# A change to a kernel

A Trainium2 kernel in Tile. Each change is traced through the code before it is run; then its result is given, and at the end why.

## The inputs

From the reference program:

~~~python
D_MODEL = 2048
BATCH = 1
SEQ = 256
DEPTH = 2
DEC_BATCH = 1
DEC_SEQ = 64
PAST_LEN = 512
CHUNK = 64
N_EVEN = (DEPTH + 1) // 2
N_ODD = DEPTH // 2
MLA_HEADS = 8
Q_RANK = 512
KV_RANK = 512
NOPE_DIM = 128
ROPE_DIM = 64
V_DIM = 128
ROPE_THETA = 10000.0
MLA_SCALE = (NOPE_DIM + ROPE_DIM) ** -0.5
MLA_QBLK = 128
MASK_NEG = -1e30
POOL_WINDOWS = (2, 4, 8, 16)
POOL_GROUPS = len(POOL_WINDOWS)
POOL_WIDTH = D_MODEL - MLA_HEADS * V_DIM
POOL_GROUP_DIM = POOL_WIDTH // POOL_GROUPS
POOL_KEEP = max(POOL_WINDOWS) - 1
IN_EVEN = Q_RANK + KV_RANK + ROPE_DIM + POOL_WIDTH
C_HEADS = 16
HEAD_F = 128
HEAD_I = D_MODEL // C_HEADS
C_FDIM = C_HEADS * HEAD_F
C_IDIM = C_HEADS * HEAD_I
IN_ODD = 2 * C_FDIM + 2 * C_IDIM
HGRN_BLK = 32
F_MIN = 1e-30
D_FF = 5632
CONV_W = 3
EPS = 1e-6
kernel_name = "mla_pool_hgrn2_convffn_stream_step"
F32 = jnp.float32
~~~

The reference program's inputs, by name, type and shape:

~~~text
x_prompt: float32 [1, 256, 2048]
x_sample: float32 [1, 64, 2048]
cache_mla_latent: float32 [1, 1, 512, 512]
cache_mla_krope: float32 [1, 1, 512, 64]
state_pool: float32 [1, 1, 15, 1024]
state_hgrn: float32 [1, 1, 16, 128, 128]
state_ffn_conv: float32 [2, 1, 2, 11264]
g_mix: float32 [2, 2048]
g_ffn: float32 [2, 2048]
g_final: float32 [2048]
w_in_a: float32 [1, 2048, 2112]
g_qa: float32 [1, 512]
w_qb: float32 [1, 512, 1536]
g_kva: float32 [1, 512]
w_uk: float32 [1, 512, 8, 128]
w_uv: float32 [1, 512, 8, 128]
w_pool: float32 [1, 4, 256, 256]
pool_scale: float32 [1, 1024]
w_out_a: float32 [1, 2048, 2048]
w_in_c: float32 [1, 2048, 8192]
lb_param: float32 [1, 2048]
g_onorm: float32 [1, 128]
w_out_c: float32 [1, 2048, 2048]
w_up: float32 [2, 2048, 11264]
conv_w: float32 [2, 3, 11264]
conv_b: float32 [2, 11264]
w_down: float32 [2, 5632, 2048]
~~~

## The kernel

This version passes the check below. Parts that the changes do not touch are left out, as marked.

~~~python
import numpy as np
import concourse.bacc as bacc
import concourse.bass as bass
import concourse.tile as tile
from concourse import mybir
from concourse.bass_utils import run_bass_kernel_spmd
F32 = mybir.dt.float32
F32R = mybir.dt.float32r
U8 = mybir.dt.uint8
AF = mybir.ActivationFunctionType
ALU = mybir.AluOpType
AX = mybir.AxisListType
P = 128
D = 2048
KD = D // P
LP, LS = 256, 64
T = LP + LS
PAST = 512
NKEY = T + PAST
DFF = 5632
MFF = DFF // P
QF = 11
NQ = MFF // QF
HEADS = 8
RD = 64
SCALE = (128 + RD) ** -0.5
CHEADS = 16
EPS = 1e-6
F_MIN = 1e-30
WINDOWS = (2, 4, 8, 16)
KEEP = 15
SUB = 8
CH = 8
RAW = 4
AHEAD = 3
NTILES = 6160
V_MIX, V_FFN, V_FIN, V_QA, V_KVA, V_PS, V_LB, V_ON, V_CNT, NV = 0, 32, 64, 80, 84, 88, 96, 112, 113, 129
LEVELS = (1, 2, 4, 8, 16, 32, 64)
class Trunk:
    def __init__(self, nc, tc, io):
        self.nc, self.tc, self.io = nc, tc, io
        self.order = []
        self.uid = 0
        self.pending = []
        self.bgs = []
        self.next_hi = self.next_lo = 0
    def name(self, s="t"):
        self.uid += 1
        return f"{s}{self.uid}"
    def psum(self):
        return self.ps.tile([P, 512], F32, tag="ps", name=self.name("ps"))
    def quad(self, dt=F32):
        return self.qp.tile([P, 4, T], dt, tag="q", name=self.name("q"))
    def tmp(self, tag, shape, dt=F32, bufs=2, pool=None):
        return (pool or self.tp).tile(shape, dt, tag=tag, bufs=bufs, name=self.name(tag))
    def load_chunk(self, c):
        if c * CH >= NTILES:
            return
        t = self.wp.tile([P, CH, P], F32, tag="raw", bufs=RAW, name=self.name("raw"))
        self.nc.sync.dma_start(t, self.io["w"][c].rearrange("p (t m) -> p t m", t=CH))
        self.raw[c] = t
    def split_hi(self, s):
        per = CH // SUB
        c, o = s // per, (s % per) * SUB
        hi = self.wp.tile([P, SUB, P], F32R, tag="whi", bufs=AHEAD + 1, name=self.name("whi"))
        self.nc.scalar.copy(hi, self.raw[c][:, o:o + SUB])
        self.whl[s] = [hi, None]
    def split_lo(self, s):
        per = CH // SUB
        c, o = s // per, (s % per) * SUB
        lo = self.wp.tile([P, SUB, P], F32R, tag="wlo", bufs=AHEAD + 1, name=self.name("wlo"))
        self.nc.vector.tensor_tensor(lo, self.raw[c][:, o:o + SUB], self.whl[s][0].bitcast(F32), op=ALU.subtract)
        self.whl[s][1] = lo
        if o + SUB == CH:
            del self.raw[c]
            self.load_chunk(c + RAW)
    def start_stream(self):
        self.raw, self.whl = {}, {}
        for c in range(RAW):
            self.load_chunk(c)
    def split_ahead(self, hi, lo):
        last = NTILES // SUB - 1
        while self.next_hi <= min(hi, last):
            self.split_hi(self.next_hi)
            self.next_hi += 1
        while self.next_lo <= min(lo, last):
            self.split_lo(self.next_lo)
            self.next_lo += 1
    def next_w(self, key, k, m):
        n = len(self.order)
        self.order.append((key, k, m))
        s, i = divmod(n, SUB)
        if i == 0:
            self.whl.pop(s - 1, None)
            self.split_ahead(s + AHEAD, s + AHEAD - 1)
        if i == 5:
            self.split_ahead(-1, s + AHEAD)
        hi, lo = self.whl[s]
        self.wpos = hi, lo, i
        return hi[:, i], lo[:, i]
    def next_w2(self, key, k, m):
        self.next_w(key, k, m)
        self.next_w(key, k, m + 1)
        hi, lo, i = self.wpos
        assert i % 2 == 1
        return tuple(t[:, i - 1:i + 1].rearrange("p a m -> p (a m)") for t in (hi, lo))
    def later(self, tiles, fn):
        self.pending.append([tiles, fn])
    def flush(self):
        while self.pending:
            todo, self.pending = self.pending, []
            for _, fn in todo:
                fn()
    def tick(self):
        for e in self.pending:
            e[0] -= 1
        due = [e for e in self.pending if e[0] <= 0]
        if due:
            self.pending = [e for e in self.pending if e[0] > 0]
            for e in due:
                e[1]()
        for e in list(self.bgs):
            e[1] -= 1
            if e[1] <= 0:
                self.step_bg(e)
    def add_bg(self, gen, delay):
        self.bgs.append([gen, delay])
    def step_bg(self, e):
        try:
            e[1] = next(e[0])
        except StopIteration:
            self.bgs.remove(e)
    def drain_bg(self):
        while self.bgs:
            self.step_bg(self.bgs[0])
    def mm(self, acc, key, k, m, xs, first, last):
        wh, wl = self.next_w(key, k, m)
        xh, xl = xs
        t = self.nc.tensor
        t.matmul(acc, wh, xh, start=first, stop=False)
        t.matmul(acc, wh, xl, start=False, stop=False)
        t.matmul(acc, wl, xh, start=False, stop=last)
        self.tick()
    def gemm(self, key, ms, ks, xs, evac, first=1, rest=1, tail=0, on_k=None, before=None):
        groups = [ms[:first]]
        i = first
        while i < len(ms):
            groups.append(ms[i:i + rest])
            i += rest
        for gi, g in enumerate(groups):
            accs = [self.psum()[:, :T] for _ in g]
            if gi == 0 and tail:
                steps = [(j, k) for j in range(len(g)) for k in ks[:-tail]]
                steps += [(j, k) for j in range(len(g)) for k in ks[-tail:]]
            else:
                steps = [(j, k) for k in ks for j in range(len(g))]
            for j, k in steps:
                if gi == 0 and on_k is not None and j == 0:
                    on_k(k)
                self.mm(accs[j], key, k, g[j], xs(k), k == ks[0], k == ks[-1])
            if gi == 0 and before is not None:
                before()
            for j, m in enumerate(g):
                evac(m, accs[j])
    def split_scaled(self, hi, lo, src, g, wait=0):
        self.nc.scalar.activation(hi, src, AF.Copy, scale=g)
        self.soon(wait, lambda: self.nc.vector.scalar_tensor_tensor(
            lo, src, g, hi.bitcast(F32), op0=ALU.mult, op1=ALU.subtract))
    def split_plain(self, hi, lo, src, wait=0):
        self.nc.scalar.copy(hi, src)
        self.soon(wait, lambda: self.nc.vector.tensor_tensor(lo, src, hi.bitcast(F32), op=ALU.subtract))
    def soon(self, wait, fn):
        if wait:
            self.later(wait, fn)
        else:
            fn()
    def new_ssq(self):
        return self.cp.tile([P, T], F32, tag="ssq", bufs=2, name=self.name("ssq"))
    def add_sq(self, ssq, src, first, wait=0):
        nc = self.nc
        if first:
            nc.scalar.activation(ssq, src, AF.Square)
        else:
            sq = self.cp.tile([P, T], F32, tag="sq", bufs=2, name=self.name("sq"))
            nc.scalar.activation(sq, src, AF.Square)
            self.soon(wait, lambda: nc.vector.tensor_add(ssq, ssq, sq))
    def std(self, ssq, n):
        p = self.psum()[:, :T]
        self.nc.tensor.matmul(p, self.ones, ssq, start=True, stop=True)
        std = self.cp.tile([P, T], F32, tag="std", bufs=1, name=self.name("std"))
        self.nc.scalar.activation(std, p, AF.Sqrt, bias=self.eps, scale=1.0 / n)
        return std
    def rstd(self, std, tag="rstd", bufs=2):
        r = self.cp.tile([P, T], F32, tag=tag, bufs=bufs, name=self.name(tag))
        self.nc.vector.reciprocal(r, std)
        return r
    def vec(self, i):
        return self.vecs[:, i:i + 1]
    def xt(self, k):
        return self.x[k // 4][:, k % 4]
    def begin_norm(self, gbase):
        self.xh = [self.quad(F32R) for _ in range(4)]
        self.xl = [self.quad(F32R) for _ in range(4)]
        self.ssq = self.new_ssq()
        self.gbase = gbase
    def prep(self, k, wait=2):
        src = self.xt(k)
        self.split_scaled(self.xh[k // 4][:, k % 4], self.xl[k // 4][:, k % 4], src, self.vec(self.gbase + k), wait)
        self.add_sq(self.ssq, src, k == 0, wait)
    def end_norm(self):
        std = self.std(self.ssq, D)
        def end():
            self.r = self.rstd(std)
        self.later(3, end)
    def spread(self, held, evac, start=4, step=4):
        self.later(start, self.end_norm)
        for i, (m, acc) in enumerate(held):
            self.later(start + 7 + step * i, lambda m=m, acc=acc: evac(m, acc))
    def xs(self, k):
        return self.xh[k // 4][:, k % 4], self.xl[k // 4][:, k % 4]
    def add_x(self, m, acc):
        self.nc.vector.tensor_add(self.xt(m), acc, self.xt(m))
    def run(self):
        nc, tc, io = self.nc, self.tc, self.io
        with (
            tc.tile_pool(name="cp", bufs=1) as self.cp,
            tc.tile_pool(name="wp", bufs=1) as self.wp,
            tc.tile_pool(name="qp", bufs=20) as self.qp,
            tc.tile_pool(name="ps", bufs=8, space=bass.MemoryType.PSUM) as self.ps,
        ):
            cp = self.cp
            self.vecs = cp.tile([P, NV], F32, name="vecs")
            nc.scalar.dma_start(self.vecs, io["vecs"])
            self.x = [self.quad() for _ in range(4)]
            nc.scalar.dma_start(self.x[0], io["x"][0])
            self.start_stream()
            for i in range(1, 4):
                nc.scalar.dma_start(self.x[i], io["x"][i])
            self.mats = cp.tile([P, 3, P], F32, name="mats")
            nc.gpsimd.dma_start(self.mats, io["mats"])
            self.ones, self.ident, self.perm = (self.mats[:, i] for i in range(3))
            self.eps = cp.tile([P, 1], F32, name="eps")
            nc.gpsimd.memset(self.eps, EPS)
            self.layer0()
            self.ffn(0, V_MIX + KD)
            self.layer1()
            self.ffn(1, None)
            self.final()
        assert len(self.order) == NTILES, len(self.order)
    def layer0(self):
        nc, tc, io = self.nc, self.tc, self.io
        with tc.tile_pool(name="l0", bufs=1) as self.tp:
            tp = self.tp
            self.latT = tp.tile([P, 4, NKEY], F32, name="latT")
            self.kpe = tp.tile([P, NKEY], F32, name="kpe")
            self.latn = tp.tile([P, 7, 512], F32, name="latn")
            self.rope = tp.tile([P, 2, T], F32, name="rope")
            for dst, src in (
                (self.rope, io["rope"]), (self.latT[:, :, T:], io["latT"]),
                (self.kpe[:, T:], io["kpe"]),
                (self.latn[LS:, 2], io["latn"][LS:, 0]), (self.latn[:, 3:], io["latn"][:, 1:]),
            ):
                nc.gpsimd.dma_start(dst, src)
            with tc.tile_pool(name="l0a", bufs=1) as self.sp:
                ys = self.project()
                self.flush()
            with tc.tile_pool(name="l0b", bufs=1) as self.sp:
                self.attention(ys)
    def project(self):
        nc, io = self.nc, self.io
        poolst = self.sp.tile([P, 8, KEEP], F32, name="poolst")
        poolout = self.sp.tile([P, 8, 2, KEEP], F32, name="poolout")
        nc.gpsimd.dma_start(poolst, io["poolst"])
        self.split_ahead(0, 0)
        self.begin_norm(V_MIX)
        for k in range(3):
            self.prep(k, 0)
        self.split_ahead(1, 1)
        def on_k(k):
            if k + 3 < KD:
                self.prep(k + 3)
        ckv = self.quad()
        st = {}
        def evac_kv(m, acc):
            if m == 0:
                st["ssq"] = self.new_ssq()
            nc.vector.tensor_tensor(ckv[:, m], acc, self.r, op=ALU.mult)
            self.add_sq(st["ssq"], ckv[:, m], m == 0, 2)
        pre = []
        self.gemm("kv", list(range(4)), list(range(KD)), self.xs, lambda m, acc: pre.append((m, acc)), first=4,
                  on_k=on_k)
        self.spread(pre, evac_kv)
        def evac_rope(m, acc):
            kr = self.tmp("kr", [P, T], bufs=1)
            nc.vector.tensor_tensor(kr, acc, self.r, op=ALU.mult)
            self.later(4, lambda: self.rotate(kr, [(self.kpe[:, :T], slice(0, P))]))
            self.later(8, lambda: nc.gpsimd.dma_start(io["o_kpe"], self.kpe[:RD, :T]))
        self.gemm("rope", [0], list(range(KD)), self.xs, evac_rope)
        def lat_std():
            st["std"] = self.std(st["ssq"], 512)
        def lat_norm():
            rkv = self.rstd(st["std"], tag="rkv", bufs=1)
            for m in range(4):
                nc.vector.scalar_tensor_tensor(
                    self.latT[:, m, :T], ckv[:, m], self.vec(V_KVA + m), rkv, op0=ALU.mult, op1=ALU.mult)
            nc.gpsimd.dma_start(io["o_lat"], self.latT[:, :, :T])
            self.lath, self.latl = self.quad(F32R), self.quad(F32R)
            nc.scalar.copy(self.lath[:, :, :LP], self.latT[:, :, :LP])
            self.later(4, lambda: nc.vector.tensor_tensor(
                self.latl[:, :, :LP], self.latT[:, :, :LP], self.lath[:, :, :LP].bitcast(F32), op=ALU.subtract))
        def lat_tr(i, n):
            p = self.psum()
            for m in range(4):
                nc.tensor.transpose(p[:, m * P:(m + 1) * P], self.latT[:, m, i * P:(i + 1) * P], self.ident)
            nc.scalar.copy(self.latn[:n, i], p[:n])
        self.later(16, lat_std)
        self.later(20, lat_norm)
        for i, n in enumerate((P, P, LS)):
            self.later(40 + 4 * i, lambda i=i, n=n: lat_tr(i, n))
        cq = self.quad()
        sq = {}
        def evac_q(m, acc):
            if m == 0:
                sq["ssq"] = self.new_ssq()
                sq["h"], sq["l"] = self.quad(F32R), self.quad(F32R)
            nc.vector.tensor_tensor(cq[:, m], acc, self.r, op=ALU.mult)
            self.add_sq(sq["ssq"], cq[:, m], m == 0, 2)
            self.split_scaled(sq["h"][:, m], sq["l"][:, m], cq[:, m], self.vec(V_QA + m), 2)
        self.gemm("q", list(range(4)), list(range(KD)), self.xs, evac_q)
        def q_std():
            sq["std"] = self.std(sq["ssq"], 512)
        def q_norm():
            self.rq = self.rstd(sq["std"], tag="rq", bufs=1)
        self.later(8, q_std)
        self.later(11, q_norm)
        self.qn = (sq["h"], sq["l"])
        ph = [self.quad(F32R) for _ in range(2)]
        pl = [self.quad(F32R) for _ in range(2)]
        NE = KEEP + LP + KEEP + LS
        def evac_z(m, acc):
            g = m // 2
            w = WINDOWS[g]
            z = self.tmp("z", [P, NE], pool=self.sp)
            nc.gpsimd.memset(z[:, :KEEP], 0.0)
            nc.gpsimd.tensor_copy(z[:, KEEP + LP:2 * KEEP + LP], poolst[:, m])
            nc.vector.tensor_tensor(z[:, KEEP:KEEP + LP], acc[:, :LP], self.r[:, :LP], op=ALU.mult)
            nc.vector.tensor_tensor(z[:, 2 * KEEP + LP:], acc[:, LP:], self.r[:, LP:], op=ALU.mult)
            nc.gpsimd.tensor_copy(poolout[:, m, 0], z[:, LP:LP + KEEP])
            nc.gpsimd.tensor_copy(poolout[:, m, 1], z[:, NE - KEEP:])
            s, h, lo = z, 1, 0
            while h < w:
                n = self.tmp("zs", [P, NE], pool=self.sp)
                nc.vector.tensor_add(n[:, lo + h:], s[:, lo + h:], s[:, lo:NE - h])
                s, lo, h = n, lo + h, 2 * h
            p = self.tmp("p", [P, T], bufs=1, pool=self.sp)
            for a, b, o in ((KEEP, LP, 0), (2 * KEEP + LP, LS, LP)):
                nc.vector.scalar_tensor_tensor(
                    p[:, o:o + b], s[:, a:a + b], 1.0 / w, z[:, a:a + b], op0=ALU.mult, op1=ALU.subtract)
            e = w - 1
            nc.vector.tensor_tensor(p[:, :e], s[:, KEEP:KEEP + e], self.vecs[:, V_CNT:V_CNT + e], op=ALU.mult)
            nc.vector.tensor_tensor(p[:, :e], p[:, :e], z[:, KEEP:KEEP + e], op=ALU.subtract)
            self.split_plain(ph[m // 4][:, m % 4], pl[m // 4][:, m % 4], p, 2)
            if m == 7:
                nc.gpsimd.dma_start(io["o_pool"], poolout)
        self.gemm("z", list(range(8)), list(range(KD)), self.xs, evac_z)
        yh = [self.quad(F32R) for _ in range(2)]
        yl = [self.quad(F32R) for _ in range(2)]
        def evac_p(m, acc):
            self.split_scaled(yh[m // 4][:, m % 4], yl[m // 4][:, m % 4], acc, self.vec(V_PS + m))
# ... lines 370 to 373 left out
        def ys(k):
            k -= 8
            return yh[k // 4][:, k % 4], yl[k // 4][:, k % 4]
# ... lines 377 to 380 left out
        nc.tensor.matmul(p, self.perm, a, start=True, stop=True)
# ... lines 382 to 385 left out
        for dst, rows in outs:
# ... lines 387 to 391 left out
    def attention(self, yp):
        nc, tc, io = self.nc, self.tc, self.io
        def pool_half(a, b, **kw):
            self.gemm("wo_a", list(range(a, b)), list(range(8, 16)), yp, self.add_x, **kw)
        pool_half(0, 6, first=2, tail=2)
# ... lines 397 to 405 left out
        pt = self.sp.tile([P, 11, P], F32, name="pt")
# ... lines 407 to 411 left out
            def evac_n(m, acc):
                q = self.tmp("qn", [P, T], pool=self.sp)
                nc.vector.tensor_tensor(q, acc, self.rq, op=ALU.mult)
                self.split_plain(qt[:, 0, m % 2], qt[:, 1, m % 2], q)
            def evac_r(m, acc):
                kr = self.tmp("kr", [P, T], bufs=1)
                nc.vector.tensor_tensor(kr, acc, self.rq, op=ALU.mult)
                b = bd[j % 2]
                self.later(5, lambda: self.rotate(
                    kr, [(b[0:64, :, 0:64], slice(0, 64)), (b[64:128, :, 64:128], slice(64, 128))]))
# ... lines 422 to 428 left out
                def evac_l(m, acc, hh=hh):
                    dst = ql[m // 2][:, m % 2, :, hh]
                    src = acc.rearrange("p (c q) -> p c q", q=64)
                    if m % 2:
                        nc.scalar.copy(dst, src)
                    else:
                        nc.vector.tensor_copy(dst, src)
# ... lines 436 to 441 left out
            def norm(u, v, o, n):
                if u == 4:
                    nc.vector.tensor_add(v[:, 4:5], v[:, 4:5], v[:, 5:6])
                nc.vector.reciprocal(v[:, 6:7], v[:, 4:5])
                nc.vector.tensor_scalar_mul(pq[:, o:o + n], pq[:, o:o + n], v[:, 6:7])
# ... lines 447 to 486 left out
        def part_e():
            oq = self.quad(F32R).rearrange("p a t -> p (a t)")[:, :1024].rearrange("p (s c) -> p s c", s=2)
            p = self.psum()
            for r in range(4):
                for kt in range(5):
                    nc.tensor.matmul(p[:, r * P:(r + 1) * P], self.latn[:, 2 + kt, r * P:(r + 1) * P],
                                     pt[:, kt if kt < 4 else 10], start=kt == 0, stop=kt == 4)
            self.split_plain(oq[:, 0], oq[:, 1], p)
            return oq.rearrange("p s (r c) -> p s r c", r=4)
# ... lines 496 to 498 left out
            def three(acc, xh, xl, w, r):
                nc.tensor.matmul(acc, xh, w[0], start=r == 0, stop=False)
                nc.tensor.matmul(acc, xl, w[0], start=False, stop=False)
                nc.tensor.matmul(acc, xh, w[1], start=False, stop=r == 3)
# ... lines 503 to 536 left out
        for j in range(4):
            ql = part_a(j + 1) if j < 3 else None
            if j:
                part_g(j - 1, v)
            part_d(pq)
            if j == 0:
                pool_half(12, KD)
            if j < 3:
                pq = part_b(j + 1, ql)
            oq = part_e()
            v = part_f(j, oq)
        ys = lambda k: (yh[k // 4][:, k % 4], yl[k // 4][:, k % 4])
        accs = [self.psum()[:, :T] for _ in range(4)]
        for k in range(6):
# ... lines 551 to 553 left out
        self.begin_norm(V_FFN)
        def evac(m, acc):
            self.add_x(m, acc)
            self.prep(m)
        acc4 = self.psum()[:, :T]
        for k in range(6):
            self.mm(acc4, "wo_a", k, 4, ys(k), k == 0, False)
        for m in range(4):
            for k in (6, 7):
                self.mm(accs[m], "wo_a", k, m, ys(k), False, k == 7)
            evac(m, accs[m])
        for k in (6, 7):
            self.mm(acc4, "wo_a", k, 4, ys(k), False, k == 7)
        evac(4, acc4)
        self.gemm("wo_a", list(range(5, KD)), list(range(8)), ys, evac)
        self.flush()
    def ffn(self, l, next_g):
        nc, tc, io = self.nc, self.tc, self.io
        with tc.tile_pool(name=f"ffn{l}", bufs=1) as self.tp:
            cw = self.tp.tile([P, 2 * MFF, 6], F32, name=self.name("cw"))
            nc.gpsimd.dma_start(cw, io["conv"][l])
            cs = self.tp.tile([P, 2 * MFF, 2, 2], F32, name=self.name("cs"))
            NE = 4 + T
            held = {}
            def conv(m, acc):
                hx = self.tmp("hx", [P, NE], bufs=4)
                nc.gpsimd.memset(hx[:, 0:2], 0.0)
                nc.gpsimd.tensor_copy(hx[:, 2 + LP:4 + LP], cw[:, m, 4:6])
                nc.vector.tensor_tensor(hx[:, 2:2 + LP], acc[:, :LP], self.r[:, :LP], op=ALU.mult)
                nc.vector.tensor_tensor(hx[:, 4 + LP:], acc[:, LP:], self.r[:, LP:], op=ALU.mult)
                nc.gpsimd.tensor_copy(cs[:, m, 0], hx[:, LP:LP + 2])
                nc.gpsimd.tensor_copy(cs[:, m, 1], hx[:, NE - 2:])
                c = self.tmp("c", [P, NE - 2], bufs=4)
                nc.scalar.activation(c, hx[:, 2:], AF.Identity, bias=cw[:, m, 3:4], scale=cw[:, m, 2:3])
                return hx, c
            def taps(m, hx, c):
                nc.vector.scalar_tensor_tensor(c, hx[:, 1:NE - 1], cw[:, m, 1:2], c, op0=ALU.mult, op1=ALU.add)
                nc.vector.scalar_tensor_tensor(c, hx[:, :NE - 2], cw[:, m, 0:1], c, op0=ALU.mult, op1=ALU.add)
            def evac_up(m, acc):
                hx, c = conv(m, acc)
                def rest_a():
                    taps(m, hx, c)
                    s = self.tmp("sa", [P, NE - 2])
                    nc.scalar.activation(s, c, AF.Silu)
                    held[m] = s
                def rest_b(uh=uh, ul=ul):
                    taps(m, hx, c)
                    s = held.pop(m - MFF)
                    u = self.tmp("u", [P, T])
                    nc.vector.tensor_tensor(u[:, :LP], s[:, :LP], c[:, :LP], op=ALU.mult)
                    nc.vector.tensor_tensor(u[:, LP:], s[:, LP + 2:], c[:, LP + 2:], op=ALU.mult)
                    i = (m - MFF) % QF
                    self.split_plain(uh[i // 4][:, i % 4], ul[i // 4][:, i % 4], u, 2)
                self.later(2, rest_a if m < MFF else rest_b)
            for q in range(NQ):
                uh = [self.quad(F32R) for _ in range(3)]
                ul = [self.quad(F32R) for _ in range(3)]
                ms = [m for j in range(QF) for m in (q * QF + j, MFF + q * QF + j)]
                if q == 0:
                    pre = []
                    def hold(m, acc):
                        pre.append((m, acc))
                    self.gemm(f"up{l}", ms[:4], list(range(KD)), self.xs, hold, first=4)
                    self.spread(pre, evac_up)
                    self.gemm(f"up{l}", ms[4:], list(range(KD)), self.xs, evac_up)
                else:
                    self.gemm(f"up{l}", ms, list(range(KD)), self.xs, evac_up)
                last = q == NQ - 1
                if last:
                    nc.gpsimd.dma_start(io["o_conv"][l], cs)
                    if next_g is not None:
                        self.begin_norm(next_g)
                    else:
                        self.ssq = self.new_ssq()
                def evac_down(m, acc):
                    self.add_x(m, acc)
                    if last:
                        if next_g is not None:
                            self.prep(m)
                        else:
                            self.add_sq(self.ssq, self.xt(m), m == 0)
                us = lambda k, q=q: (uh[(k - q * QF) // 4][:, (k - q * QF) % 4],
                                     ul[(k - q * QF) // 4][:, (k - q * QF) % 4])
                self.gemm(f"down{l}", list(range(KD)), list(range(q * QF, (q + 1) * QF)), us, evac_down,
                          first=2, tail=1)
            self.flush()
    def layer1(self):
        nc, tc, io = self.nc, self.tc, self.io
        with tc.tile_pool(name="l1", bufs=1) as self.tp:
            tp = self.tp
            self.masks = tp.tile([P, 8, P], U8, name="masks")
            t = self.tmp("hs", [P, 8, P], bufs=1)
            nc.gpsimd.dma_start(t, io["masks"])
            nc.gpsimd.tensor_copy(self.masks, t)
            self.qz = tp.tile([P, 2, P], F32, name="qz")
            nc.gpsimd.memset(self.qz, 0.0)
            self.vz = tp.tile([P, 2, P], F32, name="vz")
            nc.gpsimd.memset(self.vz, 0.0)
            lbs = tp.tile([P, 4, CHEADS], F32, name="lbs")
            lb, oml = lbs[:, 0], lbs[:, 1]
            e, rs = lbs[:, 2], lbs[:, 3]
            src = self.vecs[:, V_LB:V_LB + CHEADS]
            nc.vector.tensor_sub(e, src, src)
            nc.scalar.activation(e, e, AF.Exp)
            nc.vector.reciprocal(rs, e)
# ... lines 659 to 661 left out
            nc.vector.tensor_scalar(oml, lb, -1.0, 1.0, op0=ALU.mult, op1=ALU.add)
            self.oh = [self.quad(F32R) for _ in range(4)]
            self.ol = [self.quad(F32R) for _ in range(4)]
            cur = {}
            def evac(i, acc):
                pr, kind, hh = i // 8, i % 8 // 2, i % 2
                d = cur[pr]
                n = ("hf", "hq", "hv", "hg")[kind]
                if not hh:
                    d[n] = self.tmp(n, [P, 2 * T], bufs=2 if kind < 2 else 1)
                t = d[n]
                if not hh:
                    nc.vector.tensor_tensor(t[:, :T], acc, self.r, op=ALU.mult)
                    return
                nc.vector.tensor_tensor(t[:, T + LS:], acc[:, :LP], self.r[:, :LP], op=ALU.mult)
                nc.vector.tensor_tensor(t[:, T:T + LS], acc[:, LP:], self.r[:, LP:], op=ALU.mult)
                if kind == 2:
                    return
                s = self.tmp("hs", [P, 2 * T], bufs=1)
                nc.scalar.activation(s, t, AF.Sigmoid)
                def rest_f():
                    k = d["hk"] = self.tmp("hk", [P, 2 * T], bufs=2)
                    for j in range(2):
                        h, c = 2 * pr + j, slice(j * T, (j + 1) * T)
                        nc.vector.tensor_scalar(s[:, c], s[:, c], oml[:, h:h + 1], lb[:, h:h + 1],
                                                op0=ALU.mult, op1=ALU.add)
                    nc.vector.tensor_scalar_max(t, s, F_MIN)
                    nc.vector.tensor_scalar(k, s, -1.0, 1.0, op0=ALU.mult, op1=ALU.add)
                def rest_qg():
                    nc.vector.tensor_tensor(t, t, s, op=ALU.mult)
                self.later(5, rest_qg if kind else rest_f)
            ks = list(range(KD))
            for pr in range(CHEADS // 2):
                cur[pr] = {}
                ms = [8 * pr + i for i in range(8)]
                if pr == 0:
                    pre = []
                    self.gemm("in_c", ms[:4], ks, self.xs, lambda m, acc: pre.append((m, acc)), first=4)
                    self.spread(pre, evac)
                else:
                    self.gemm("in_c", ms[:4], ks, self.xs, evac)
                self.add_bg(self.hgrn(pr, cur[pr]), 32 if pr == 0 else 11)
                self.gemm("in_c", ms[4:], ks, self.xs, evac)
            ys = lambda k: (self.oh[k // 4][:, k % 4], self.ol[k // 4][:, k % 4])
            self.gemm("wo_c", list(range(KD)), list(range(8)), ys, self.add_x)
            self.drain_bg()
            self.begin_norm(V_FFN + KD)
            def evac2(m, acc):
                self.add_x(m, acc)
                self.prep(m)
            self.gemm("wo_c", list(range(KD)), list(range(8, 16)), ys, evac2)
            self.flush()
    def hgrn(self, pr, d):
        nc, io = self.nc, self.io
        NW = 5
        q, k, f = d["hq"], d["hk"], d["hf"]
        s0 = self.tmp("s0", [P, 2, P], bufs=1)
        nc.gpsimd.dma_start(s0, io["s0"][2 * pr:2 * pr + 2].rearrange("h d v -> d h v"))
        at = self.tmp("at", [P, NW, P], bufs=1)
        nc.gpsimd.memset(at, 0.0)
        def win(t, w):
            return t[:, w * P:(w + 1) * P]
        def five(fn):
            a, b = self.psum(), self.psum()
            for w in range(NW):
                fn(a[:, w * P:(w + 1) * P] if w < 4 else b[:, :P], w)
            return a.rearrange("p (w c) -> p w c", c=P), b[:, :P].rearrange("p (w c) -> p w c", c=P)
        def level(skip=None):
            def one(o, w):
                if w != skip:
                    nc.tensor.matmul(o, win(k, w), win(q, w), start=True, stop=True)
            return five(one)
        def place(i, p, skip=None):
            spans = ((0, 4, 0), (4, 5, 1)) if skip is None else ((0, 2, 0), (3, 4, 0), (4, 5, 1))
            for a, b, j in spans:
                src = p[j][:, a:b] if j == 0 else p[j]
                nc.vector.copy_predicated(at[:, a:b], self.masks[:, i:i + 1].to_broadcast([P, b - a, P]), src)
        def turn(src, name):
            dst = self.tmp(name, [P, NW, P], bufs=1)
            a, b = five(lambda o, w: nc.tensor.transpose(o, win(src, w), self.ident))
            nc.scalar.copy(dst[:, :4], a)
            nc.scalar.copy(dst[:, 4:], b)
            return dst
        p = level()
        yield 2
# ... lines 747 to 750 left out
        for i, hb in enumerate(LEVELS):
            p = level(2 if hb == 64 else None)
            yield 2
            nb = 2 * T // (2 * hb)
            qv, kv = (t.rearrange("p (b two h) -> p b two h", two=2, h=hb) for t in (q, k))
            tv = tot.rearrange("p (b two) -> p b two", two=2)
            for a, b in ((0, 2), (3, 5)) if hb == 64 else ((0, nb),):
                qs, kl = qv[:, a:b, 1], kv[:, a:b, 0]
                nc.vector.tensor_tensor(qs, qs, tv[:, a:b, 0:1].to_broadcast([P, b - a, hb]), op=ALU.mult)
                nc.vector.tensor_tensor(kl, kl, tv[:, a:b, 1:2].to_broadcast([P, b - a, hb]), op=ALU.mult)
            nt = self.tmp(f"tot{hb}", [P, nb], bufs=1)
            nc.vector.tensor_tensor(nt, tv[:, :, 0], tv[:, :, 1], op=ALU.mult)
            place(i + 1, p, 2 if hb == 64 else None)
            if hb == 32:
                ts = nt
            tot = nt
            yield 4
        kt = turn(k, "kt")
        nc.gpsimd.tensor_copy(self.qz[:, 0, :LS], q[:, LP:T])
        nc.gpsimd.tensor_copy(self.qz[:, 1, LS:], q[:, T:T + LS])
        yield 2
        vt = turn(d["hv"], "vt")
        yield 2
        nc.gpsimd.tensor_copy(self.vz[:LS, 0], vt[:LS, 2])
        nc.gpsimd.tensor_copy(self.vz[LS:, 1], vt[LS:, 2])
        yield 4
        sa, sb = self.psum(), self.psum()
# ... lines 778 to 783 left out
        so = self.tmp("so", [P, 2, 2, P], bufs=1)
        nc.scalar.copy(s1, sa[:, :2 * P].rearrange("p (j v) -> p j v", v=P))
        yield 2
        for j in range(2):
            nc.vector.scalar_tensor_tensor(so[:, j, 0], s1[:, j], tot[:, 3 * j + 1:3 * j + 2],
                                           sa[:, (2 + j) * P:(3 + j) * P], op0=ALU.mult, op1=ALU.add)
            nc.vector.scalar_tensor_tensor(so[:, j, 1], s0[:, j], ts[:, 4 + j:5 + j],
                                           sb[:, j * P:(j + 1) * P], op0=ALU.mult, op1=ALU.add)
        nc.gpsimd.dma_start(io["o_hgrn"][2 * pr:2 * pr + 2].rearrange("h d a v -> d h a v"), so)
        yield 3
        def out(o, w):
            nc.tensor.matmul(o, at[:, w], vt[:, w], start=True, stop=w in (0, 3))
            if w in (1, 4):
                nc.tensor.matmul(o, win(q, w), s1[:, w // 3], start=False, stop=True)
            if w == 2:
                for j in range(2):
                    nc.tensor.matmul(o, self.qz[:, j], s0[:, j], start=False, stop=j == 1)
# ... lines 801 to 806 left out
        nc.vector.reduce_sum(st[:, 0, :NW], on, axis=AX.X)
        nc.scalar.activation(st[:, 1, :NW], st[:, 0, :NW], AF.Sqrt, bias=self.eps, scale=1.0 / P)
        yield 5
        nc.vector.reciprocal(st[:, 2, :NW], st[:, 1, :NW])
        for o, a, b in ((oa, 0, 4), (ob, 4, 5)):
            nc.vector.tensor_tensor(on[:, a:b], o, st[:, 2, a:b].unsqueeze(2).to_broadcast([P, b - a, P]), op=ALU.mult)
        yield 5
        ya, yb = five(lambda o, w: nc.tensor.transpose(o, on[:, w], self.ident))
        yield 2
        g = d["hg"].rearrange("p (w c) -> p w c", c=P)
        for y, a, b in ((ya, 0, 4), (yb, 4, 5)):
            nc.vector.scalar_tensor_tensor(g[:, a:b], y, self.vec(V_ON), g[:, a:b], op0=ALU.mult, op1=ALU.mult)
        g = d["hg"]
        parts = []
        for j, (c, o, n) in enumerate(((0, 0, T), (T + LS, 0, LP), (T, LP, LS))):
            h = 2 * pr + (j > 0)
            parts.append((self.oh[h // 4][:, h % 4, o:o + n], self.ol[h // 4][:, h % 4, o:o + n], g[:, c:c + n]))
        for hi, lo, src in parts:
            nc.scalar.copy(hi, src)
        yield 3
        for hi, lo, src in parts:
            nc.vector.tensor_tensor(lo, src, hi.bitcast(F32), op=ALU.subtract)
    def final(self):
        nc, io = self.nc, self.io
        r = self.rstd(self.std(self.ssq, D))
        for i in range(4):
            for j in range(4):
                nc.vector.scalar_tensor_tensor(
                    self.x[i][:, j], self.x[i][:, j], self.vec(V_FIN + 4 * i + j), r, op0=ALU.mult, op1=ALU.mult)
            nc.sync.dma_start(io["o_y"][i], self.x[i])
def constants():
    mats = np.zeros((P, 3, P), np.float32)
    mats[:, 0] = 1.0
    mats[:, 1] = np.eye(P, dtype=np.float32)
    for o in range(P):
        mats[o // 64 * 64 + (o % 64 + 32) % 64, 2, o] = 1.0
    inv = (10000.0 ** (-np.arange(0, RD, 2) / RD)).astype(np.float32)
    pos = np.concatenate([np.arange(LP), PAST + np.arange(LS)]).astype(np.float32)
    ang = (pos[:, None] * inv[None, :]).astype(np.float64)
    c, s = np.cos(ang).astype(np.float32).T, np.sin(ang).astype(np.float32).T
    rope = np.stack([np.concatenate([c, c, c, c]), np.concatenate([-s, s, -s, s])], axis=1)
    a = np.arange(P)
    masks = np.zeros((P, 8, P), np.float32)
    masks[:, 0] = np.eye(P)
    for i, hb in enumerate(LEVELS):
        sb, tb = a[:, None] // hb, a[None, :] // hb
        masks[:, i + 1] = (sb % 2 == 0) & (tb == sb + 1)
    return mats, np.ascontiguousarray(rope), masks
def columns(v):
    return np.asarray(v, np.float32).reshape(-1, P).T
def kernel(x_prompt, x_sample, cache_mla_latent, cache_mla_krope, state_pool, state_hgrn, state_ffn_conv,
           g_mix, g_ffn, g_final, w_in_a, g_qa, w_qb, g_kva, w_uk, w_uv, w_pool, pool_scale, w_out_a,
           w_in_c, lb_param, g_onorm, w_out_c, w_up, conv_w, conv_b, w_down):
    A = np.asarray
    mats, rope, masks = constants()
    xT = np.concatenate([A(x_prompt)[0], A(x_sample)[0]]).T
    cl, ck = A(cache_mla_latent)[0, 0], A(cache_mla_krope)[0, 0]
# ... lines 864 to 869 left out
    mat = {
        "q": wi[:, :512], "kv": wi[:, 512:1024], "rope": np.concatenate([wi[:, 1024:1088]] * 2, axis=1),
        "z": wi[:, 1088:],
        "qb": np.concatenate([wq[:, :, :128].reshape(512, -1), wq[:, :, 128:].reshape(512, -1)], axis=1),
# ... lines 874 to 882 left out
    for l in range(2):
        mat[f"up{l}"], mat[f"down{l}"] = A(w_up)[l], A(w_down)[l]
    vecs = np.concatenate([
        columns(A(g_mix)), columns(A(g_ffn)), columns(g_final), columns(A(g_qa)[0]), columns(A(g_kva)[0]),
        columns(A(pool_scale)[0]), columns(A(lb_param)[0]), columns(A(g_onorm)[0]),
# ... lines 888 to 891 left out
    ins = {
        "x": xT.reshape(4, 4, P, T).transpose(0, 2, 1, 3),
        "vecs": vecs, "mats": mats, "rope": rope, "masks": masks,
        "poolst": sp.T.reshape(8, P, KEEP).transpose(1, 0, 2),
        "latT": cl.T.reshape(4, P, PAST).transpose(1, 0, 2),
        "kpe": np.concatenate([ck.T, ck.T]),
        "latn": latn.reshape(5, P, 512).transpose(1, 0, 2),
        "conv": conv.reshape(2, 6, 2 * MFF, P).transpose(0, 3, 2, 1),
        "s0": A(state_hgrn)[0, 0],
    }
    outs = {
        "o_y": (4, P, 4, T), "o_lat": (P, 4, T), "o_kpe": (RD, T), "o_pool": (P, 8, 2, KEEP),
        "o_conv": (2, P, 2 * MFF, 2, 2), "o_hgrn": (CHEADS, P, 2, P),
    }
    nc = bacc.Bacc("TRN2", target_bir_lowering=False, num_devices=1)
    ins = {n: np.ascontiguousarray(a) for n, a in ins.items()}
    io = {n: nc.dram_tensor(n, a.shape, mybir.dt.from_np(a.dtype), kind="ExternalInput").ap() for n, a in ins.items()}
    io["w"] = nc.dram_tensor("w", (NTILES // CH, P, CH * P), F32, kind="ExternalInput").ap()
    for n, s in outs.items():
        io[n] = nc.dram_tensor(n, s, F32, kind="ExternalOutput").ap()
# ... lines 912 to 926 left out
    C = np.ascontiguousarray
# ... lines 928 to 935 left out
~~~

## The check

Each version is built for the chip and then run in the instruction-level simulator with its race detector on. The run must end, and the outputs must be finite and agree with the reference within bounds. A version can fail by a data race, a semaphore race, a deadlock, NaN or inf, wrong values, a read of memory that it has not written, or a refusal by the build. The simulator fills memory that was never written with NaN and refuses most reads of bytes that still belong to an earlier tile. Tile gives a tile its slot at its first write; tiles of one tag take their slots in the order in which the code first writes them, while other ready work may be reordered; a deadlock over slots is found when the kernel is built.

## Change 1, to the kernel above

~~~diff
--- before.py
+++ after.py
@@ -53,12 +53,18 @@
         return self.qp.tile([P, 4, T], dt, tag="q", name=self.name("q"))
     def tmp(self, tag, shape, dt=F32, bufs=2, pool=None):
         return (pool or self.tp).tile(shape, dt, tag=tag, bufs=bufs, name=self.name(tag))
-    def load_chunk(self, c):
+    def load_chunk(self, c, parts=1):
         if c * CH >= NTILES:
             return
         t = self.wp.tile([P, CH, P], F32, tag="raw", bufs=RAW, name=self.name("raw"))
-        self.nc.sync.dma_start(t, self.io["w"][c].rearrange("p (t m) -> p t m", t=CH))
+        src = self.io["w"][c].rearrange("p (t m) -> p t m", t=CH)
+        n = CH // parts
+        for i in range(parts):
+            self.nc.sync.dma_start(t[:, i * n:(i + 1) * n], src[:, i * n:(i + 1) * n])
         self.raw[c] = t
+    def warm(self, func):
+        t = self.cp.tile([P, 1], F32, tag="warm", bufs=1, name=self.name("warm"))
+        self.nc.scalar.activation(t, self.eps, func)
     def split_hi(self, s):
         per = CH // SUB
         c, o = s // per, (s % per) * SUB
@@ -74,10 +80,6 @@
         if o + SUB == CH:
             del self.raw[c]
             self.load_chunk(c + RAW)
-    def start_stream(self):
-        self.raw, self.whl = {}, {}
-        for c in range(RAW):
-            self.load_chunk(c)
     def split_ahead(self, hi, lo):
         last = NTILES // SUB - 1
         while self.next_hi <= min(hi, last):
@@ -212,7 +214,7 @@
         def end():
             self.r = self.rstd(std)
         self.later(3, end)
-    def spread(self, held, evac, start=4, step=4):
+    def spread(self, held, evac, start=4, step=8):
         self.later(start, self.end_norm)
         for i, (m, acc) in enumerate(held):
             self.later(start + 7 + step * i, lambda m=m, acc=acc: evac(m, acc))
@@ -229,18 +231,23 @@
             tc.tile_pool(name="ps", bufs=8, space=bass.MemoryType.PSUM) as self.ps,
         ):
             cp = self.cp
+            self.eps = cp.tile([P, 1], F32, name="eps")
+            nc.gpsimd.memset(self.eps, EPS)
+            self.warm(AF.Sqrt)
             self.vecs = cp.tile([P, NV], F32, name="vecs")
+            self.x = [self.quad() for _ in range(4)]
+            self.raw, self.whl = {}, {}
             nc.scalar.dma_start(self.vecs, io["vecs"])
-            self.x = [self.quad() for _ in range(4)]
-            nc.scalar.dma_start(self.x[0], io["x"][0])
-            self.start_stream()
+            nc.sync.dma_start(self.x[0][:, 0], io["x"][0, :, 0])
+            self.load_chunk(0, 2)
+            for k in range(1, 4):
+                nc.scalar.dma_start(self.x[0][:, k], io["x"][0, :, k])
             for i in range(1, 4):
+                self.load_chunk(i)
                 nc.scalar.dma_start(self.x[i], io["x"][i])
             self.mats = cp.tile([P, 3, P], F32, name="mats")
-            nc.gpsimd.dma_start(self.mats, io["mats"])
+            nc.sync.dma_start(self.mats, io["mats"])
             self.ones, self.ident, self.perm = (self.mats[:, i] for i in range(3))
-            self.eps = cp.tile([P, 1], F32, name="eps")
-            nc.gpsimd.memset(self.eps, EPS)
             self.layer0()
             self.ffn(0, V_MIX + KD)
             self.layer1()
@@ -255,12 +262,12 @@
             self.kpe = tp.tile([P, NKEY], F32, name="kpe")
             self.latn = tp.tile([P, 7, 512], F32, name="latn")
             self.rope = tp.tile([P, 2, T], F32, name="rope")
-            for dst, src in (
-                (self.rope, io["rope"]), (self.latT[:, :, T:], io["latT"]),
+            nc.sync.dma_start(self.rope, io["rope"])
+            self.misc = (
+                (self.latT[:, :, T:], io["latT"]),
                 (self.kpe[:, T:], io["kpe"]),
                 (self.latn[LS:, 2], io["latn"][LS:, 0]), (self.latn[:, 3:], io["latn"][:, 1:]),
-            ):
-                nc.gpsimd.dma_start(dst, src)
+            )
             with tc.tile_pool(name="l0a", bufs=1) as self.sp:
                 ys = self.project()
                 self.flush()
@@ -270,12 +277,25 @@
         nc, io = self.nc, self.io
         poolst = self.sp.tile([P, 8, KEEP], F32, name="poolst")
         poolout = self.sp.tile([P, 8, 2, KEEP], F32, name="poolout")
-        nc.gpsimd.dma_start(poolst, io["poolst"])
-        self.split_ahead(0, 0)
+        def load_misc():
+            for dst, src in (*self.misc, (poolst, io["poolst"])):
+                nc.sync.dma_start(dst, src)
+        self.later(50, load_misc)
         self.begin_norm(V_MIX)
-        for k in range(3):
+        hi = self.wp.tile([P, SUB, P], F32R, tag="whi", bufs=AHEAD + 1, name="whi_first")
+        lo = self.wp.tile([P, SUB, P], F32R, tag="wlo", bufs=AHEAD + 1, name="wlo_first")
+        raw = self.raw[0]
+        self.whl[0] = [hi, lo]
+        self.next_hi = self.next_lo = 1
+        for k, a in ((0, 0), (1, SUB // 2)):
+            c = slice(a, a + SUB // 2)
+            nc.scalar.copy(hi[:, c], raw[:, c])
             self.prep(k, 0)
+            nc.vector.tensor_tensor(lo[:, c], raw[:, c], hi[:, c].bitcast(F32), op=ALU.subtract)
+        del self.raw[0]
+        self.load_chunk(RAW)
         self.split_ahead(1, 1)
+        self.prep(2, 0)
         def on_k(k):
             if k + 3 < KD:
                 self.prep(k + 3)
@@ -625,6 +645,7 @@
                         self.begin_norm(next_g)
                     else:
                         self.ssq = self.new_ssq()
+                        self.later(40, lambda: self.warm(AF.Sqrt))
                 def evac_down(m, acc):
                     self.add_x(m, acc)
                     if last:
@@ -829,11 +850,19 @@
     def final(self):
         nc, io = self.nc, self.io
         r = self.rstd(self.std(self.ssq, D))
-        for i in range(4):
-            for j in range(4):
-                nc.vector.scalar_tensor_tensor(
-                    self.x[i][:, j], self.x[i][:, j], self.vec(V_FIN + 4 * i + j), r, op0=ALU.mult, op1=ALU.mult)
-            nc.sync.dma_start(io["o_y"][i], self.x[i])
+        for k in range(KD):
+            i, j = divmod(k, 4)
+            nc.vector.scalar_tensor_tensor(
+                self.x[i][:, j], self.x[i][:, j], self.vec(V_FIN + k), r, op0=ALU.mult, op1=ALU.mult)
+            if k == 0:
+                nc.sync.dma_start(io["o_y"][0, :, 0], self.x[0][:, 0])
+            elif k % 2 == 0:
+                eng = nc.scalar if k % 4 == 0 else nc.sync
+                for c in ((k - 1, k),) if j else ((k - 1,), (k,)):
+                    ii, jj = divmod(c[0], 4)
+                    eng.dma_start(io["o_y"][ii, :, jj:jj + len(c)], self.x[ii][:, jj:jj + len(c)])
+            elif k == KD - 1:
+                nc.sync.dma_start(io["o_y"][i, :, j], self.x[i][:, j])
 def constants():
     mats = np.zeros((P, 3, P), np.float32)
     mats[:, 0] = 1.0
~~~

### Trace

1. The hunks in order.
 - `load_chunk` gains `parts`: several DMAs into slices of one "raw" tile.
 - `warm` writes a [P,1] tile of tag "warm" in `cp`, reading `self.eps`.
 - `start_stream` is removed and its work goes into `run`.
 - `spread` default `step` goes from 4 to 8. Its callers are `project`, `ffn` and `layer1`.
 - `run`: `eps` moves to the front, `x[0]` is loaded in four slices, and `mats` goes to the sync queue.
 - `layer0`/`project`: `rope` is loaded first and the other small loads become `self.misc`, issued at tick 50. Stream tile 0 is split in halves.
 - `ffn`: `later(40, ... warm)` in the last quarter of the last layer.
 - `final`: stores in slices on two queues.

2. `load_chunk(0, 2)`: CH=8, n=4, slices 0:4 and 4:8, which cover the tile. Other calls have `parts=1`, slice 0:8. The source slices match in shape. The queue is SP and no cast is made. This closes.

3. `warm`: `activation(t, self.eps, func)` runs on ScalarE over SBUF. `nc.gpsimd.memset(self.eps, EPS)` stands before the first call, so `eps` is written. The tile has no reader, and the second "warm" tile (bufs=1) only waits for the first activation. Closed.

4. `run`: is every slice of `x[0]` loaded? `x[0][:, 0]` goes on sync, and k=1,2,3 on scalar. `load_chunk(0)` and then `load_chunk(1..3)` give four "raw" tiles for RAW=4. `self.raw, self.whl` are created before the first `load_chunk`. `mats` is first read by `std`, which comes later in code. Closed.

5. The first split in `project`: `hi` and `lo` take the first "whi" and "wlo" slots. The loop covers 0:4 with `prep(0, 0)` and 4:8 with `prep(1, 0)`; `prep(2, 0)` follows. `next_hi = next_lo = 1`, then `split_ahead(1, 1)` makes tile 1. `del self.raw[0]` and `load_chunk(4)` match what `split_lo(0)` did. At n=0, `next_w` calls `split_ahead(3, 2)` and finds `whl[0]`. Closed.

6. `load_misc` at tick 50: the kv gemm has 4·16 = 64 ticks, so it is emitted inside it. The past columns of `latT`, `kpe` and `latn` are for attention, and `poolst` is read first in `evac_z`. `lat_tr` writes `latn[:LS, 2]` while the DMA writes `latn[LS:, 2]`, so they are disjoint. `rope` is loaded before `project`. Closed.

7. `spread` with step 8: `later(start + 7 + step * i, ...)` gives ticks 11, 19, 27, 35 instead of 11, 15, 19, 23. Each caller must be timed against what follows it.

8. `project`. Count ticks from the end of the kv gemm. The rope gemm takes ticks 1 to 16. Then `self.later(16, lat_std)` is due at tick 32 and `self.later(20, lat_norm)` at 36. `evac_kv` runs at 11, 19, 27 and 35. Its squares for m=1,2,3 are added by `self.add_sq(st["ssq"], ckv[:, m], m == 0, 2)` two ticks later, at 21, 29 and 37. Does `lat_std` at 32 see all four? It does not: `std` emits its matmul over `ssq` before the m=3 square is added. At step 4 the last add was at 25, before 32.

9. Effect of step 8: `rkv` divides by the root of three of four blocks' sum of squares over 512, so `o_lat` comes out too large by about sqrt(4/3) for blocks of similar size. `ckv[:, 3]` itself is written at 35, before `lat_norm` at 36, so the values are finite. This is a wrong value, noticed only when outputs are compared at the end.

10. `ffn`: `evac_up` for 0, 44, 1, 45 is at 11, 19, 27, 35; the following gemm evacuates m=2 at 16 and m=46 at 32. `held[0]` is set at 13 and popped at 21; `held[2]` set at 18 and popped at 34; `held[1]` set at 29 and popped at 37; `held[3]` set at 50. Could two "sa" slots block? At 29 the third "sa" tile takes the slot whose last reader was emitted at 21. No pop precedes its set. Closed.

11. PSUM banks: the four held accumulators leave at 11, 19, 27, 35, beside the `std` bank and one accumulator per 16 ticks. In `ffn` that is at most six banks of 8. Closed.

12. `layer1`, pr=0: `evac` for i=0..3 at 11, 19, 27, 35. i=1 makes `hf` complete, and `rest_f` at 24 creates `d["hk"]`. i=2 (kind 1, hh=0) at 27 creates `hq` and writes only `t[:, :T]`. i=3 at 35 writes `t[:, T + LS:]` and `t[:, T:T + LS]`, with `rest_qg` at 40.

13. The consumer: `self.add_bg(self.hgrn(pr, cur[pr]), 32 if pr == 0 else 11)` is called right after `spread`. `tick` decrements that delay once per `mm`, so the first step of `hgrn` runs at tick 32. Before its first `yield 2` it does `q, k, f = d["hq"], d["hk"], d["hf"]` and `p = level()`. All three keys exist at 32, so there is no KeyError.

14. `level()` with `skip=None` issues `matmul(o, win(k, w), win(q, w))` for w=0..4, reading `q` columns 0 to 640. Columns 320 to 640 are windows 2 (from its middle), 3 and 4. Who has written `hq[:, 320:640]` by tick 32? The only writer among the printed lines is `evac` i=3, emitted at 35. A dependency follows the order of the code, so the matmuls get no wait on that later write; the later write instead waits for them. At step 4, i=3 was at 23 and `rest_qg` at 28, both before 32.

15. What do those bytes hold? `hq` is the first tile of its tag in pool "l1", which is opened after "l0" and "ffn0" have closed. They are either never written or left from an earlier tile. Both are in the check's list of refused or NaN-filled reads. The left-out lines of `hgrn` come after this `yield`, so they cannot supply the write. Those left out of `layer1` precede `evac`, and `hq` is created inside `evac`.

16. `final`: k=0 stores column 0; k=2 stores (1,2); k=4 stores (3),(4), one per tile; and so on to k=14 with (13,14) and k=15 alone. All 16 columns are stored after their multiply. The `warm` in `ffn(1)` fires within 176 down ticks. Both close.

17. Weighing: step 8 makes the latent normalisation wrong on every schedule, but the values are finite and seen only at the final comparison. Step 14 reads half of `hq` before any write, also on every schedule, and stops the run in layer 1 before any comparison. The forecast is the read of unwritten or stale bytes, with wrong values as the second candidate.

Verdict before the run: it reads memory that it has not written, or goes out of bounds (chance of passing: 2 in 100).

### Result

The version read memory that it had not written, or went out of bounds.

~~~text
RuntimeError: Attempt to read data for sbuf tensor hq1924_13820 (id: 1609) accessed memory that's potentially conflicting with
  - latn_102 (line 263, 
~~~

## Trying a fix

Step 14 found this: the read of `hq1924_13820` (id 1609) before `evac` i=3 writes its second half; the old bytes belong to `latn_102` (line 263), where the message is cut. `step=4` at this caller restores the order; step 8's `lat_std` slip gets the same.

~~~diff
--- before.py
+++ after.py
@@ -310,5 +310,5 @@
         self.gemm("kv", list(range(4)), list(range(KD)), self.xs, lambda m, acc: pre.append((m, acc)), first=4,
                   on_k=on_k)
-        self.spread(pre, evac_kv)
+        self.spread(pre, evac_kv, step=4)
         def evac_rope(m, acc):
             kr = self.tmp("kr", [P, T], bufs=1)
@@ -719,5 +719,5 @@
                     pre = []
                     self.gemm("in_c", ms[:4], ks, self.xs, lambda m, acc: pre.append((m, acc)), first=4)
-                    self.spread(pre, evac)
+                    self.spread(pre, evac, step=4)
                 else:
                     self.gemm("in_c", ms[:4], ks, self.xs, evac)
~~~

With `step=4`, `evac` i=3 runs at tick 23 and `rest_qg` at 28, before `hgrn` at 32; the last `ssq` add runs at 25, before `lat_std` at 32. Both callers regain the passing version's order, so tile slots and PSUM banks gain no new load there. `ffn` keeps step 8 and closes in steps 10 and 11. The remaining risk is a fault in the later layers or in the sliced stores of `final`, which the stop hid. Chance of passing: 93 in 100.

The patched version passed the check.

The run confirms that the patched version ends with agreeing outputs; it was not run on a chip. The patch cures the early `hq` read: all four evacuations and `rest_qg` are traced before `hgrn` starts. It gives up the wider spacing in `project` and `layer1` and keeps it in `ffn`. Raising the delay of 32 in `add_bg` past tick 40 was another place for the `hq` read; no run tried it. No run tested the `project` hunk alone, so the runs do not show that it is needed; only the count of ticks does.

## Why change 1 failed

Tile orders accesses as the code traces them: a read traced before a write does not wait for it. That is how Tile traces accesses; the refusal of an earlier tile's bytes is stated in the check. Before the change, `step=4` put the last evacuation and its gating ahead of `hgrn`. A chip would be harmed too (not run): by the code, the matmul takes stale bytes and ungated values.

The trace in hindsight. The forecast was right; steps 12 to 14 decided it. Step 14 is false in "The only writer among the printed lines is `evac` i=3": `rest_qg` also writes all of `hq`, at 40, and `hgrn` later scales parts of it. Both are traced after the first `level()`, so the conclusion holds. It also missed that columns 0 to 320 were read before gating. The result settles step 15's choice: an earlier tile's bytes. Step 6 is false in saying that the past columns of `latT` are for attention: `lat_tr` with i=2, in `project`, transposes columns 256 to 384, and those from 320 on are past columns. Their load is traced earlier, in the kv gemm, so the step's conclusion holds. Step 8's second fault is absent from the patched version, where the last square is again added before `lat_std`; the wrong values it predicts were never seen in a run.

To carry over. When a delay between deferred writers grows, recompute the tick of the last write, including follow-up steps it queues, against every fixed-delay consumer such as a background generator, for each caller of the shared helper.
